# A change to a kernel

A Trainium2 kernel in Tile. Each change is traced through the code before it is run; then its result is given, and at the end why.

## The inputs

From the reference program:

~~~python
D_MODEL = 2048
BATCH = 1
SEQ = 256
DEPTH = 2
GRID_W = 64
CTX_LEN = 256
N_MIXERS = 4
NORM_EPS = 1e-6
POOL_WINDOWS = (2, 4, 8, 16)
POOL_GROUP = D_MODEL // len(POOL_WINDOWS)
NA_HEAD_DIM = 64
NA_HEADS = D_MODEL // NA_HEAD_DIM
NA_KH = 8
NA_KW = 16
ROPE_BASE = 10000.0
SG_CHUNK = 128
SG_WIDTH = D_MODEL
SG_GROUPS = 16
RW_HEAD_DIM = 64
RW_HEADS = D_MODEL // RW_HEAD_DIM
RW_DECAY_LORA = max(32, int(round(1.8 * D_MODEL ** 0.5 / 32)) * 32)
RW_ICLR_LORA = max(32, int(round(1.8 * D_MODEL ** 0.5 / 32)) * 32)
RW_GATE_LORA = max(32, int(round(0.6 * D_MODEL ** 0.8 / 32)) * 32)
RW_GN_EPS = 64e-5
D_FF = 5504
kernel_name = "hybrid_pool_natten_gmlp_rwkv7_dit"
~~~

The reference program's inputs, by name, type and shape:

~~~text
x: float32 [1, 256, 2048]
c: float32 [1, 2048]
ctx: float32 [1, 256, 2048]
c_ctx: float32 [2048]
norm1_g: float32 [2, 2048]
norm2_g: float32 [2, 2048]
w_mod: float32 [2, 2048, 12288]
b_mod: float32 [2, 12288]
ffn_w_gate: float32 [2, 2048, 5504]
ffn_w_up: float32 [2, 2048, 5504]
ffn_conv_w: float32 [2, 3, 5504]
ffn_conv_b: float32 [2, 5504]
ffn_w_down: float32 [2, 5504, 2048]
final_norm_g: float32 [2048]
pool_w: float32 [1, 4, 512, 512]
pool_b: float32 [1, 2048]
pool_scale: float32 [1, 2048]
na_w_qkv: float32 [1, 2048, 6144]
na_rpb: float32 [1, 32, 15, 31]
na_w_o: float32 [1, 2048, 2048]
sg_w_in: float32 [0, 2048, 4096]
sg_b_in: float32 [0, 4096]
sg_norm_g: float32 [0, 2048]
sg_w_s: float32 [0, 16, 128, 128]
sg_b_s: float32 [0, 16, 128]
sg_w_o: float32 [0, 2048, 2048]
rw_mu: float32 [0, 2, 6, 2048]
rw_w_rkv: float32 [0, 3, 2048, 2048]
rw_w0: float32 [0, 2, 2048]
rw_w1: float32 [0, 2, 2048, 96]
rw_w2: float32 [0, 2, 96, 2048]
rw_a0: float32 [0, 2, 2048]
rw_a1: float32 [0, 2, 2048, 96]
rw_a2: float32 [0, 2, 96, 2048]
rw_g1: float32 [0, 2048, 256]
rw_g2: float32 [0, 256, 2048]
rw_k_k: float32 [0, 2048]
rw_k_a: float32 [0, 2048]
rw_r_k: float32 [0, 32, 64]
rw_ln_g: float32 [0, 2048]
rw_ln_b: float32 [0, 2048]
rw_w_o: float32 [0, 2048, 2048]
~~~

## The kernel

This version passes the check below. Parts that the changes do not touch are left out, as marked.

~~~python
from contextlib import ExitStack
import numpy as np
import concourse.bass as bass
import concourse.tile as tile
from concourse import mybir
from concourse.masks import make_identity
from concourse._compat import with_exitstack
F32 = mybir.dt.float32
F32R = mybir.dt.float32r
AF = mybir.ActivationFunctionType
ALU = mybir.AluOpType
AX = mybir.AxisListType
PSUM = bass.MemoryType.PSUM
P = 128
D = 2048
KT = D // P
T = 256
F = 5504
NF = F // P
H = 32
W = 64
EPS = 1e-6
MASKED = -1.0e30
PAD = 8
POOL_WINDOWS = (2, 4, 8, 16)
NS = 8
NC = 6
LEAD = 18
RATE = 20
PMAX = 30
PACE = 3.5
NRH = 3
GATES = (16, 22)
_VEC = [
# ... lines 35 to 40 left out
_OFF = {}
# ... lines 42 to 45 left out
NVEC = _n
@with_exitstack
def kernel_body(ctx: ExitStack, tc: tile.TileContext, xT, cxT, wmod, wg, wu, wd, wp,
                         wq, wv, wo, vec, cc, rope, inv, strips, out):
    nc = tc.nc
    main = ctx.enter_context(tc.tile_pool(name="main", bufs=1))
    wst = ctx.enter_context(tc.tile_pool(name="wst", bufs=3))
    whp = ctx.enter_context(tc.tile_pool(name="whp", bufs=3))
    ap0 = ctx.enter_context(tc.tile_pool(name="ap0", bufs=1))
    pp = ctx.enter_context(tc.tile_pool(name="pp", bufs=1, space=PSUM))
    nbank = [None]
    def bank(tag, name):
        if tag == "d" and nbank[0] is not None:
            nbank[0] += 1
            if nbank[0] % 4 == 0:
                tag = "m"
        return pp.tile([P, 512], F32, tag=tag, bufs={"gu": 4, "d": 3, "m": 1}[tag], name=name)
    def flat(a):
        return a.rearrange("p s t -> p (s t)")
    vt = main.tile([P, NVEC], F32, name="vt")
    nc.sync.dma_start(vt, vec)
    def V(name):
        a, b = _OFF[name]
        return vt[:, a:b]
    ones = main.tile([P, P], F32, name="ones")
    nc.gpsimd.memset(ones, 1.0)
    minus_half = main.tile([P, 4], F32, name="minus_half")
    nc.gpsimd.memset(minus_half, -0.5)
    ident = main.tile([P, P], F32, name="ident")
    make_identity(nc, ident)
    sc2 = main.tile([P, KT, 2], F32, name="sc2")
    nc.sync.dma_start(sc2, cc)
    nc.scalar.activation(sc2, sc2, AF.Silu)
    hl = main.tile([P, KT, T], F32, name="hl")
# ... lines 80 to 82 left out
    RING = {"wst": 3, "wm": 2, "wa": 1}
    rooms = ["wst"] * 3 + ["wm"] * 2 + ["wa"]
    def lend(ks):
        rooms[:] = [r for r in rooms if r in RING or r in ks] + [k for k in ks if k not in rooms]
    def stage(name):
        r = rooms.pop(0)
        rooms.append(r)
        if r in RING:
            return wst.tile([P, 1024], F32, tag=r, bufs=RING[r], name=name)
        return ap0.tile([P, 1024], F32, tag=f"A{r}", name=name)
    LAST = [None]
    def load(src, cols, name):
        ts = []
        for j in range(0, cols, 1024):
            n = min(1024, cols - j)
            t = stage(f"{name}_{j}")
            LAST[0] = nc.sync.dma_start(t[:, :n], src(j, j + n)).ins
            ts.append((t, n))
        return ts
    def split(ts, name, share=0):
        parts = []
        for j, (t, n) in enumerate(ts):
            turn[0] += 1
            pools = [whp] * 3 + extra
            pool = pools[turn[0] % len(pools)]
            hi = pool.tile([P, 1024], F32R, tag="wh", name=f"{name}h{j}")
            lo = pool.tile([P, 1024], F32R, tag="wl", name=f"{name}l{j}")
            with ExitStack() as behind:
                for ins in hold:
                    behind.enter_context(tc.issue_after(ins))
                nc.scalar.copy(hi[:, :n], t[:, :n])
                eng = nc.gpsimd if share and turn[0] % share == 0 else nc.vector
                eng.tensor_tensor(lo[:, :n], t[:, :n], hi[:, :n].bitcast(F32), op=ALU.subtract)
            parts.append((hi, lo))
        return parts
    def ld(src, name, share=0):
        return split(load(lambda a, b: src[:, a:b], 2048, name), name, share)
    modT = {}
    both = (0, 1)
    def by_row(ps, at):
        return ps.rearrange("p (i j c) -> p i c j", i=4, j=4)[:, :, at : at + 2, :]
    def finish_mod(l, ch, mt):
        which, q = divmod(ch, 4)
        mt2 = flat(mt)
        nc.vector.tensor_tensor(mt2, mt2, V(f"bm_{l}")[:, 8 * ch : 8 * ch + 8], op=ALU.add)
        if which in (1, 4):
            nc.vector.scalar_tensor_tensor(mt2, mt2, 1.0, V(f"g{1 if which == 1 else 2}_{l}")[:, 8 * q : 8 * q + 8],
                                           op0=ALU.add, op1=ALU.mult)
        modT[l, ch] = mt
    def mod_pe(chs, sc, pool):
        ps = bank("m", f"mod{chs[0]}")
        for c, ch in enumerate(chs):
            for g in range(4):
                ts = load(lambda a, b: wmod[0, ch, g, :, a:b], 2048, f"wm0_{ch}_{g}")
                for j in range(4):
                    at = 32 * (4 * g + j) + 30 - 2 * c
                    nc.tensor.matmul(ps[32 * j : 32 * j + 32, :], sc[:, at : at + 32],
                                     ts[j // 2][0][:, 512 * (j % 2) : 512 * (j % 2) + 512],
                                     start=(c == 0 and g == 0), stop=(ch == chs[-1] and g == 3),
                                     tile_position=(0, 32 * j))
                if ch == chs[-1] and g == 3:
                    ev = pool.tile([P, 512], F32, tag="t2", name=f"modev{ch}")
# ... lines 145 to 147 left out
        with tc.high_priority() if ch in (0, 4, 8, 16) else ExitStack():
# ... lines 149 to 151 left out
            for c, ch in enumerate(chs):
                r = main.tile([P, 4, 2], F32, name=f"modT0_{ch}")
                nc.vector.tensor_reduce(out=r, in_=by_row(p2, 2 * c), axis=AX.X, op=ALU.add)
                finish_mod(0, ch, r)
    m0 = main.tile([P, 4, 4, 2], F32, name="modT0")
    for q in range(4):
        modT[0, 20 + q] = m0[:, q]
    m1 = main.tile([P, 24, 4, 2], F32, name="modT1")
    for ch in range(24):
        modT[1, ch] = m1[:, ch]
    def mod_pieces(pool):
        sums = pool.tile([P, 32, 16], F32, name="modr")
# ... lines 164 to 166 left out
        def fold(acc, at, name):
            t = f0.tile([P, 512], F32, tag="t2", name=f"modu_{name}")
            nc.vector.transpose(t, acc)
            ins = nc.vector.tensor_reduce(out=sums[:, at], in_=t.rearrange("p (k r) -> p k r", r=32), axis=AX.X,
                                          op=ALU.add)
            folded[:] = [ins.ins]
        tags = ["wm"] * 2
        def staged(name):
            tags.append(tags.pop(0))
            if tags[-1] == "macc":
                return pool.tile([P, 1024], F32, tag="macc", bufs=1, name=name)
            return wst.tile([P, 1024], F32, tag="wm", bufs=RING["wm"], name=name)
        def sums_of(name):
            return wst.tile([P, 1024], F32, tag="wa", bufs=1, name=name).rearrange("p (s n) -> p s n", s=2)
# ... lines 181 to 211 left out
        def second_gates():
# ... lines 213 to 228 left out
            for k in range(0, KT, 2):
# ... lines 230 to 235 left out
                yield 1.5
            tags.append("macc")
        def spread(lo, n, c, name):
            with tc.high_priority():
# ... lines 240 to 260 left out
    def M(l, which, k, s):
        return modT[l, which * 4 + k // 4][:, k % 4, s : s + 1]
    class Norm:
        def __init__(self, streams, pool, name, ends=1):
            self.streams, self.pool, self.name, self.ends = streams, pool, name, ends
            self.n = T * len(streams)
            self.acc = None
            self.last = []
        def add(self, h_of, k):
            sq = self.pool.tile([P, 512], F32, tag="t2", name=f"{self.name}q{k}")
            with self.urgent(k):
                for s in self.streams:
                    nc.scalar.activation(sq[:, T * s : T * s + T], h_of(s)[:, k, :], AF.Square)
                if k >= KT - self.ends:
                    self.last.append(sq)
                elif self.acc is None:
                    self.acc = sq
                else:
                    nc.vector.tensor_tensor(self.acc[:, : self.n], self.acc[:, : self.n], sq[:, : self.n], op=ALU.add)
        def urgent(self, k):
            return tc.high_priority() if self.ends > 1 and k >= KT - self.ends - 1 else ExitStack()
        def totals(self):
            nj = self.n // P
            sqs = [self.acc] + self.last
            na = len(sqs)
            ps = bank("d", f"{self.name}s")
            for i, sq in enumerate(sqs):
# ... lines 288 to 290 left out
            v = main.tile([P, 4], F32, name=f"{self.name}v")[:, :nj]
# ... lines 292 to 294 left out
        def power(self, v):
            nc.gpsimd.tensor_tensor(v, v, minus_half[:, : v.shape[1]], op=ALU.pow)
        def spread(self, v, js, pb):
            dg = self.pool.tile([P, 512], F32, tag="t2", name=f"{self.name}d{js[0]}")
            for i, j in enumerate(js):
                nc.vector.tensor_scalar(dg[:, P * i : P * i + P], ident, v[:, j : j + 1], None, op0=ALU.mult)
            n = P * len(js)
            nc.tensor.matmul(pb[:, :n], ones, dg[:, :n], start=True, stop=True)
            return pb
        def rstd(self):
            v = self.totals()
            self.power(v)
            return self.spread(v, range(self.n // P), bank("d", f"{self.name}b"))
        def each(self):
            with tc.high_priority():
                v = self.totals()
                for i in range(0, self.n // P, 2):
                    self.power(v[:, i : i + 2])
                return [self.spread(v, range(i, i + 2), bank("d", f"{self.name}b{i}")) for i in range(0, self.n // P, 2)]
    A = {}
    def normalise(l, which, h_of, streams, rstd, pool, ks=range(KT), keep=A):
        for k in ks:
            a = ap0.tile([P, 2, 2, T], F32R, tag=f"A{k}", name=f"A{k}_{l}_{which}")
            y = pool.tile([P, 2, T], F32, tag="t2", name=f"nrm{l}{which}{k}")
            for s in streams:
# ... lines 320 to 322 left out
                nc.scalar.activation(a[:, 0, s, :], y[:, s], AF.Identity, bias=M(l, which, k, s))
                if l == 0 and k % 2 and k < 12:
                    nc.scalar.activation(y[:, s], y[:, s], AF.Identity, bias=M(l, which, k, s))
                    nc.gpsimd.tensor_tensor(a[:, 1, s, :], y[:, s], a[:, 0, s, :].bitcast(F32), op=ALU.subtract)
# ... lines 327 to 329 left out
            keep[k] = a
            if l == 1 and k == 1:
                hold[:] = [ins.ins]
    chunks = [list(range(f, min(f + 4, NF))) for f in range(0, NF, 4)]
    v_first = []
    with ExitStack() as ph0:
        p0 = ph0.enter_context(tc.tile_pool(name="p0", bufs=1, reuse_waits="tile"))
        f0 = ph0.enter_context(tc.tile_pool(name="f0", bufs=6, reuse_waits="tile"))
        hc = p0.tile([P, KT, T], F32, name="hc")
        away = ph0.enter_context(tc.tile_pool(name="away", bufs=1, space=bass.MemoryType.DRAM))
        home = [away.tile([P, 4, 2, T], F32, name=f"home{g}") for g in range(4)]
        def h_of(s):
            return hc if s else hl
        def act_tile(name, dt):
            return f0.tile([P, 2, 512], dt, tag="act", bufs=7, name=name)
        PART = {}
        wsh = p0.tile([P, 2, NS, 2], F32, name="wsh")
        def late(f):
            res = []
            for q in range(2):
# ... lines 350 to 352 left out
                else:
                    with ExitStack() as now:
                        if f == NC:
                            now.enter_context(tc.high_priority())
                        r = f0.tile([P, 512], F32, tag="t2", name=f"late{f}_{q}")
                        nc.vector.tensor_tensor(r, HELD[f, q], late_norm[0], op=ALU.mult)
                for s in both:
                    v = r[:, T * s : T * s + T]
                    nc.scalar.activation(v, v, AF.Identity, bias=wsh[:, q, f, s : s + 1])
                res.append(r)
            return res
        def gate0(f, pg, pu):
            g1 = f0.tile([P, 2, T], F32, tag="t2", name=f"g1_{f}")
# ... lines 366 to 371 left out
            sg = f0.tile([P, 512], F32, tag="t2", name=f"sg_{f}")
            nc.scalar.activation(sg, flat(g1), AF.Silu)
            nc.vector.tensor_tensor(sg, sg, pu, op=ALU.mult)
            if f == NS - 1:
                a = mp.tile([P, 2, 512], F32R, tag="macc", bufs=1, name=f"act_{f}")
# ... lines 377 to 384 left out
        HELD = {}
        late_norm = []
        with ExitStack() as phs:
            st = phs.enter_context(tc.tile_pool(name="st", bufs=2, reuse_waits="tile"))
            sc = st.tile([P, 32 * KT + 30], F32, bufs=1, name="sc")
# ... lines 390 to 398 left out
            rs1 = st.tile([P, 512], F32, bufs=1, name="rs1")
            nc.scalar.copy(rs1, pr)
            n2 = Norm(both, p0, "n2")
            n2.acc = p0.tile([P, 512], F32, name="n2acc")
            nc.gpsimd.memset(n2.acc, 0.0)
            n2.pool = f0
            WP = T + 2 * PAD
            pads = []
            for j in range(2):
                t = st.tile([P, 2, WP], F32, bufs=1, name=f"pad{j}")
                nc.gpsimd.memset(t, 0.0)
                pads.append(t)
            shs = []
            for j in range(2):
                t = st.tile([P, 158], F32, bufs=1, name=f"sh{j}")
                nc.gpsimd.memset(t, 0.0)
                shs.append(t)
            READY = set()
            shifted = []
            added = []
            def shifts(g):
                READY.add(g)
                v = shs[g % 2][:, 30:].rearrange("p (k c) -> p k c", c=32)
                shifted[:] = [nc.vector.tensor_copy(v[:, :, 0:2], modT[0, 12 + g]).ins]
            def mods():
                for g in range(4):
                    for chs in ([g, 4 + g], [8 + g], [16 + g], [12 + g]) if g else ([4], [0], [8], [16], [12]):
                        yield from mod_pe(chs, sc, f0)
                    shifts(g)
            pump0 = mods()
            done = [0]
            def need(n):
                while done[0] < n:
                    next(pump0, None)
                    done[0] += 1
            STEPS = (9, 9, 9, 9, 13, 13, 17, 17)
            def windows(pad, win, name):
                src, w = pad, 1
                while w < win:
                    n = WP - 2 * w + 1
                    if w == 1:
                        dst = st.tile([P, 2, WP], F32, tag="ws", name=name)[:, 0 : pad.shape[1]]
                    nc.vector.tensor_tensor(dst[:, :, :n], src[:, :, :n], src[:, :, w : w + n], op=ALU.add)
                    src, w = dst, 2 * w
                return src, PAD - win // 2
            def pooled(pf, pad, inv_t, win, name):
                src, o = windows(pad, win, name)
                for s in both:
                    nc.gpsimd.tensor_tensor(pf[:, s, :], src[:, s, o : o + T], inv_t, op=ALU.mult)
                nc.vector.tensor_tensor(pf, pf, pad[:, :, PAD : PAD + T], op=ALU.subtract)
            def parts_of(pf, k):
                ph = ap0.tile([P, 2, 2, T], F32R, tag=f"A{k}", name=f"ph{k}")
                nc.scalar.copy(ph[:, 0], pf)
                nc.vector.tensor_tensor(ph[:, 1], pf, ph[:, 0].bitcast(F32), op=ALU.subtract)
                return ph
            def pool_mm(ps, parts, pa, i, m):
                hi, lo = parts[i // 2]
                c = 512 * (i % 2) + P * m
                rh, rl = flat(pa[i][:, 0]), flat(pa[i][:, 1])
                nc.tensor.matmul(ps, hi[:, c : c + P], rh, start=(i == 0), stop=False)
                nc.tensor.matmul(ps, hi[:, c : c + P], rl, start=False, stop=False)
                nc.tensor.matmul(ps, lo[:, c : c + P], rh, start=False, stop=(i == 3))
            def mixer(g):
                win = POOL_WINDOWS[g]
                inv_t = st.tile([P, T], F32, bufs=1, tag="inv", name=f"inv{g}")
                nc.sync.dma_start(inv_t, inv[:, g, :])
                gsc = st.tile([P, 8], F32, bufs=1, name=f"gsc{g}")
                gbi = st.tile([P, 8], F32, bufs=1, name=f"gbi{g}")
                pa = []
                banks = []
                if g == 0:
                    z = ap0.tile([P, 1024], F32, tag="A6", name="z")[:, 0:T]
                    one = pads[1][:, 0:1]
                    nc.gpsimd.memset(one[:, :, PAD : PAD + T], 1.0)
                    src, o = windows(one, win, "wz")
                    nc.vector.tensor_tensor(z, src[:, 0, o : o + T], inv_t, op=ALU.mult)
                    nc.vector.tensor_scalar(z, z, -1.0, None, op0=ALU.add)
                    pfs = []
                    for k in range(4):
                        if k % 2 == 0:
                            room = ap0.tile([P, 2, 2, T], F32, tag=f"A{4 + k // 2}", name=f"pf{k}")
                        pad = pads[k % 2]
                        for s in both:
                            nc.vector.tensor_tensor(pad[:, s, PAD : PAD + T], h_of(s)[:, k, :], rs1[:, T * s : T * s + T],
                                                    op=ALU.mult)
                        pfs.append(room[:, k % 2])
                        pooled(pfs[k], pad, inv_t, win, f"ws{k}")
                    yield
                    parts = ld(wp[0], "wp0")
                    yield
                    for k in range(4):
                        for s in both:
                            v = pfs[k][:, s, :]
                            nc.scalar.activation(v, v, AF.Copy, scale=M(0, 1, k, s))
                            nc.vector.scalar_tensor_tensor(v, z, M(0, 0, k, s), v, op0=ALU.mult, op1=ALU.add)
                        pa.append(parts_of(pfs[k], k))
                    yield
                    banks = [bank("gu", f"pm0_{m}") for m in range(4)]
                    for i in range(4):
                        for m in range(4):
                            pool_mm(banks[m], parts, pa, i, m)
                for i in range(4 if g else 0):
                    k = 4 * g + i
                    pad = pads[k % 2]
                    y = f0.tile([P, 2, T], F32, tag="t2", name=f"py{k}")
                    for s in both:
                        nc.vector.scalar_tensor_tensor(y[:, s], h_of(s)[:, k, :], M(0, 1, k, s), rs1[:, T * s : T * s + T],
                                                       op0=ALU.mult, op1=ALU.mult)
                        nc.scalar.activation(pad[:, s, PAD : PAD + T], y[:, s], AF.Identity, bias=M(0, 0, k, s))
                    pf = f0.tile([P, 2, T], F32, tag="t2", name=f"pf{k}")
                    pooled(pf, pad, inv_t, win, f"ws{k}")
                    pa.append(parts_of(pf, k))
                    if i == 3:
                        parts = ld(wp[g], f"wp{g}")
                    yield
                nc.vector.tensor_tensor(gsc, modT[0, 8 + g].rearrange("p i s -> p (i s)"), V("ps")[:, 8 * g : 8 * g + 8],
                                        op=ALU.mult)
                nc.vector.tensor_tensor(gbi, gsc, V("pb")[:, 8 * g : 8 * g + 8], op=ALU.mult)
                for m in range(4):
                    if banks:
                        ps = banks[m]
                    else:
                        ps = bank("d", f"pm{g}_{m}")
                        for i in range(4):
                            pool_mm(ps, parts, pa, i, m)
                    k = 4 * g + m
                    y = f0.tile([P, 2, T], F32, tag="t2", name=f"pz{k}")
                    for s in both:
                        j = 2 * m + s
                        v = ps[:, T * s : T * s + T]
                        if g == 0 and s == 0:
                            nc.vector.tensor_scalar(y[:, s], v, gsc[:, j : j + 1], gbi[:, j : j + 1],
                                                    op0=ALU.mult, op1=ALU.add)
                        else:
                            nc.scalar.activation(y[:, s], v, AF.Identity, scale=gsc[:, j : j + 1], bias=gbi[:, j : j + 1])
                        eng = nc.vector if g == 0 and s == 0 else nc.gpsimd
                        eng.tensor_tensor(h_of(s)[:, k, :], h_of(s)[:, k, :], y[:, s], op=ALU.add)
                    if g:
                        n2.add(h_of, k)
                    if m % 2:
                        yield
                for i in range(4):
                    k = 4 * g + i
                    a = ap0.tile([P, 2, 2, T], F32R, tag=f"A{k}", name=f"Ad{k}")
                    for s in both:
                        nc.scalar.activation(a[:, 0, s, :], h_of(s)[:, k, :], AF.Copy, scale=M(0, 4, k, s))
                        nc.vector.scalar_tensor_tensor(a[:, 1, s, :], h_of(s)[:, k, :], M(0, 4, k, s),
                                                       a[:, 0, s, :].bitcast(F32), op0=ALU.mult, op1=ALU.subtract)
                    A[k] = a
                    if i == 1:
                        yield
                yield
                for m in range(0 if g else 4):
                    n2.add(h_of, m)
                yield
            sums = []
            def early_shifts(g, c, sh, ts):
                pw = bank("d", f"pw{g}_{c}")
                for i in range(4):
                    at = 32 * i + 30 - 2 * c
                    for jj, (t, n) in enumerate(ts):
                        w = t.rearrange("p (f c) -> p f c", c=512)
                        nc.tensor.matmul(pw[32 * i : 32 * i + 32, 256 * jj : 256 * jj + 256], sh[:, at : at + 32],
                                         w[:, :, P * i : P * i + P], start=True, stop=True, tile_position=(0, 32 * i))
                if (g, c) == (0, 0):
                    sums[:] = [act_tile("shsum", F32)[:, 0]]
                    nc.scalar.copy(sums[0], pw)
                    return
                old = sums[0]
                if (g, c) == (3, 0):
                    sums[0] = flat(st.tile([P, 2, WP], F32, tag="ws", name="shlast"))[:, 0:512]
                nc.vector.tensor_tensor(sums[0], old, pw, op=ALU.add)
            def partial(g, sh, between):
                step = 0
                c = 0
                for fa in range(0, NS, 4):
                    for q, (nm, wsrc) in enumerate((("g", wg), ("u", wu))):
                        if step:
                            ahead.clear()
                        if ahead:
                            ts, parts = ahead
                        else:
                            ts = load(lambda a, b: wsrc[0, fa + a // 512 : fa + b // 512, :, 512 * g : 512 * g + 512]
                                      .rearrange("f p c -> p f c"), 2048, f"wc{nm}{g}_{fa}")
                            parts = split(ts, f"wc{nm}{g}_{fa}")
                        for j in range(4):
                            f = fa + j
                            between(2 * step)
                            if j == (3 if fa == 0 and q == 0 else 0):
                                need(20 * g + 21)
                                assert g in READY
                                early_shifts(g, c, sh, ts)
                            if f >= NC:
                                if g == 0:
                                    HELD[f, q] = bank("gu", f"c{nm}_{f}")
                                ps = HELD[f, q]
                                first, final = g == 0, g == 3
                            else:
                                ps = bank("d", f"c{nm}{g}_{f}")
                                first = final = True
                            hi, lo = parts[j // 2]
                            for i in range(4):
                                o = 512 * (j % 2) + P * i
                                xh, xl = flat(A[4 * g + i][:, 0]), flat(A[4 * g + i][:, 1])
                                nc.tensor.matmul(ps, hi[:, o : o + P], xh, start=(first and i == 0), stop=False)
                                nc.tensor.matmul(ps, hi[:, o : o + P], xl, start=False, stop=False)
                                ins = nc.tensor.matmul(ps, lo[:, o : o + P], xh, start=False, stop=(final and i == 3))
                                if i == 1:
                                    between(2 * step + 1)
                            step += 1
                            first_tile.append(ins.ins)
                            if f >= NC:
                                continue
                            if g == 0:
                                if q == 0:
                                    PART[f] = act_tile(f"part{f}", F32)
                                nc.scalar.copy(PART[f][:, q], ps)
                            else:
                                ins = nc.vector.tensor_tensor(PART[f][:, q], PART[f][:, q], ps, op=ALU.add)
                                if g == 3:
                                    added.append(ins.ins)
                        c += 1
                        if g < 3 or q == 0:
                            continue
                        p2 = bank("d", f"pt{fa}")
                        for i in range(4):
                            nc.tensor.transpose(p2[:, P * i : P * i + P], sums[0][:, P * i : P * i + P], ident)
                        for qq in range(2):
                            nc.vector.tensor_reduce(out=wsh[:, qq, fa : fa + 4, :], in_=by_row(p2, fa + 2 * qq), axis=AX.X,
                                                    op=ALU.add)
            lend(range(7, KT))
            ahead = []
            first_tile = []
            first = mix = mixer(0)
            for n in (0, 8, 11, 13, 17, 17, 17):
                need(n)
                if n == 17 and not ahead:
                    ahead.append(load(lambda a, b: wg[0, a // 512 : b // 512, :, 0:512].rearrange("f p c -> p f c"), 2048,
                                      "wcg0_0"))
                elif len(ahead) == 1:
                    ahead.append(split(ahead[0], "wcg0_0"))
                next(mix)
            rstd = None
            BACK = {(2, 31): range(4, 8), (3, 9): range(8, 12), (3, 17): ()}
            for g in range(4):
                lend((range(8, KT), [*range(12, KT), *range(4)], range(8), range(4, 12))[g])
                mix = mixer(g + 1) if g < 3 else None
                todo = [20 * g + 20 + n for n in STEPS] if g < 3 else []
                last = [14]
                F = {}
                rstd = n2.acc
                def between(half):
                    if g or half > 1:
                        with tc.issue_after(first_tile[0]) if (g, half) == (0, 2) else ExitStack():
                            need(min(20 * g + LEAD + RATE * (half + 1) // 32, 20 * g + LEAD + PMAX))
                    if (g, half) == (0, 4):
                        next(first)
                    if (g, half) in BACK:
                        lend(BACK[g, half])
                    if g == 3 and half == NRH:
                        n2.total = n2.totals()
                        n2.power(n2.total)
                    if g == 3 and half == NRH + 1:
                        nc.scalar.copy(rstd, n2.spread(n2.total, range(4), bank("d", "n2b")))
                        late_norm.append(rstd)
                    if todo and done[0] > todo[0] and half >= last[0] + 2:
                        last[0] = half
                        todo.pop(0)
                        next(mix)
                    k = (half - NRH - 1) // 2
                    if g == 3 and 0 <= k < 12 and (half - NRH) % 2:
                        with ExitStack() as behind:
                            for ins in shifted + added[-2:-1]:
                                behind.enter_context(tc.issue_after(ins))
                            normalise(0, 3, h_of, both, rstd, f0, range(k, k + 1), keep=F)
                    e = (half - 14) // 2
                    if g == 3 and half % 2 == 0 and 0 <= e < 8:
                        with tc.issue_after(LAST[0]):
                            nc.sync.dma_start(home[e // 2][:, :, e % 2], h_of(e % 2)[:, 4 * (e // 2) : 4 * (e // 2) + 4, :])
                    if g == 3 and half in GATES:
                        e = GATES.index(half)
                        acts[e], _ = gate0(e, *late(e))
                partial(g, shs[g % 2], between)
                for n in todo:
                    need(n)
                    next(mix)
            need(81)
            nbank[0] = 0
            A.update(F)
        whx = ph0.enter_context(tc.tile_pool(name="whx", bufs=1, reuse_waits="tile"))
        mp = ph0.enter_context(tc.tile_pool(name="mp", bufs=1, reuse_waits="tile"))
        quad = mp.tile([P, 4, 32], F32, name="quad")
        extra.append(whx)
        pieces = mod_pieces(mp)
        owed = [0.0]
        scaled = [False]
        kept = [False]
        unscaled = [3]
        def part():
            cost = next(pieces, 1e9)
            if cost == "scaled":
                scaled[0] = True
            elif cost == "kept":
                kept[0] = unscaled[0] > 0
            else:
                owed[0] -= cost
        def pump():
            rooms[:] = ["wst"] * 3
            owed[0] += PACE
            while owed[0] > 0.0 and not kept[0]:
                part()
        def gu_mm(ps, parts, ks):
            for k in ks:
                hi, lo = parts[k // 8]
                c = P * (k % 8)
                xh, xl = flat(A[k][:, 0]), flat(A[k][:, 1])
                nc.tensor.matmul(ps, hi[:, c : c + P], xh, start=(k == 0), stop=False)
                nc.tensor.matmul(ps, hi[:, c : c + P], xl, start=False, stop=False)
                nc.tensor.matmul(ps, lo[:, c : c + P], xh, start=False, stop=(k == KT - 1))
        def gu0(f):
            res = []
            both_parts = []
            for nm, wsrc in (("g", wg), ("u", wu)):
                parts = ld(wsrc[0, f], f"w{nm}0_{f}")
                if f > NS:
                    pump()
                ps = bank("gu", f"{nm}0_{f}")
                gu_mm(ps, parts, range(12 if f == NS else KT))
                res.append(ps)
                both_parts.append(parts)
            for ps, parts in zip(res, both_parts) if f == NS else ():
                gu_mm(ps, parts, range(12, KT))
            return res
        n3 = Norm(both, f0, "n3", 2)
        def down0(c, fs, acts, after=None):
            n = len(fs)
            last = c == len(chunks) - 1
            while c > 2 and not scaled[0]:
                part()
            for mg in range(4):
                parts = split(load(lambda a, b: wd[0, mg, :, fs[0] + a // 512 : fs[0] + b // 512, :], 512 * n, f"wd0_{c}_{mg}"),
                              f"wd0_{c}_{mg}")
                if c > 0:
                    pump()
                for m in range(4):
                    ps = bank("d", f"d0_{c}_{mg}_{m}")
                    for i in range(n):
                        hi, lo = parts[i // 2]
                        o = 512 * (i % 2) + P * m
                        xh, xl = acts[i]
                        nc.tensor.matmul(ps, hi[:, o : o + P], xh, start=(i == 0), stop=False)
                        nc.tensor.matmul(ps, hi[:, o : o + P], xl, start=False, stop=False)
                        nc.tensor.matmul(ps, lo[:, o : o + P], xh, start=False, stop=(i == n - 1))
                    k = 4 * mg + m
                    if last:
                        with n3.urgent(k):
                            for s in both:
                                nc.vector.scalar_tensor_tensor(h_of(s)[:, k, :], ps[:, T * s : T * s + T], M(0, 5, k, s),
                                                               h_of(s)[:, k, :], op0=ALU.mult, op1=ALU.add)
                        n3.add(h_of, k)
                    else:
                        y = f0.tile([P, 2, T], F32, tag="t2", name=f"dy{c}_{k}") if c else None
                        for s in both:
                            v = ps[:, T * s : T * s + T]
                            if c == 0:
                                nc.scalar.copy(h_of(s)[:, k, :], v)
                                continue
                            if scaled[0]:
                                nc.scalar.activation(y[:, s], v, AF.Copy, scale=M(0, 5, k, s))
                            else:
                                nc.scalar.copy(y[:, s], v)
                            nc.gpsimd.tensor_tensor(h_of(s)[:, k, :], h_of(s)[:, k, :], y[:, s], op=ALU.add)
                if after is not None:
                    after()
            unscaled[0] -= 1
            kept[0] = kept[0] and unscaled[0] > 0
        r6 = late(NC)
        normalise(0, 3, h_of, both, rstd, f0, range(12, KT))
        res = gu0(NS)
        acts[NC], sg = gate0(NC, *r6)
        rest = [e for e in range(NS) if e not in acts]
        def more():
            e = rest.pop(0) if rest else None
            if e is not None:
                acts[e], _ = gate0(e, *late(e))
        while rest and rest[0] < 4:
            more()
        down0(0, chunks[0], [acts[f] for f in chunks[0]], more)
        while rest:
            more()
        acts[NS], sg = gate0(NS, *res)
        for c, fs in enumerate(chunks):
            if c < 2:
                continue
            fs = [f for f in fs if f > NS]
            for f in fs:
                acts[f], sg = gate0(f, *gu0(f))
            down0(c - 1, chunks[c - 1], [acts[f] for f in chunks[c - 1]])
        prev = (len(chunks) - 1, chunks[-1], [acts[f] for f in chunks[-1]])
        down0(*prev)
        for _ in pieces:
            pass
        rooms.extend(["wm"] * 2 + ["wa"])
        extra.clear()
        rstd = [r[:, 0:T] for r in n3.each()]
        _values(bank, nc, ld, A, wv, 0, lambda ks: normalise(1, 0, h_of, both, rstd, f0, ks), v_first)
        hold.clear()
    tail = _attention(tc, ap0, bank, ld, A, M, hl, wq, wv, wo, rope, strips, ident, v_first)
    with ExitStack() as ph2:
        f1 = ph2.enter_context(tc.tile_pool(name="f1", bufs=8, reuse_waits="tile"))
        whx = ph2.enter_context(tc.tile_pool(name="whx1", bufs=3, reuse_waits="tile"))
        extra.extend([whx] * 3)
        def h_lat(s):
            return hl
        n4 = Norm((0,), f1, "n4", 2)
        for k in range(KT):
            n4.add(h_lat, k)
        rstd = n4.each()[0]
        B = {}
        def norm_b(ks):
            for k in ks:
                a = ap0.tile([P, 2, 2, T], F32R, tag=f"A{k}", name=f"B{k}")[:, 0]
                y = f1.tile([P, 512], F32, tag="t2", name=f"nrmB{k}")[:, 0:T]
                nc.vector.scalar_tensor_tensor(y, hl[:, k, :], M(1, 4, k, 0), rstd[:, 0:T], op0=ALU.mult, op1=ALU.mult)
                nc.scalar.activation(a[:, 0], y, AF.Identity, bias=M(1, 3, k, 0))
                if k % 2:
                    z = f1.tile([P, 512], F32, tag="t2", name=f"nrmBz{k}")[:, 0:T]
                    nc.scalar.activation(z, y, AF.Identity, bias=M(1, 3, k, 0))
                    nc.gpsimd.tensor_tensor(a[:, 1], z, a[:, 0].bitcast(F32), op=ALU.subtract)
                else:
                    ins = nc.vector.scalar_tensor_tensor(a[:, 1], y, M(1, 3, k, 0), a[:, 0].bitcast(F32),
                                                         op0=ALU.add, op1=ALU.subtract)
                B[k] = a
                if k == 9:
                    hold[:] = [ins.ins]
        def gu1(f):
            res = []
            pre = None
            if f == 0:
                pre = [load(lambda a, b: w[1, f][:, a:b], 2048, f"w{nm}1_{f}") for nm, w in (("g", wg), ("u", wu))]
                for q, ts in enumerate(pre):
                    first = split(ts[:1], f"w{q}1_{f}_0")
                    hold[:] = [tail]
                    pre[q] = first + split(ts[1:], f"w{q}1_{f}_1")
                    hold.clear()
                norm_b(range(KT))
            elif f == 2:
                hold.clear()
            for q, (nm, wsrc) in enumerate((("g", wg), ("u", wu))):
                parts = pre[q] if pre else ld(wsrc[1, f], f"w{nm}1_{f}", 2 if f % 4 > 1 else 0)
                ps = bank("gu", f"{nm}1_{f}")
                for j, (hi, lo) in enumerate(parts):
# ... lines 851 to 853 left out
                    for k in range(8 * j, 8 * j + 8):
                        c = P * (k % 8)
                        nc.tensor.matmul(ps[:, T:], lo[:, c : c + P], B[k][:, 0], start=False, stop=(k == KT - 1))
                res.append(ps)
            return res
        def gate1(f, banks):
            res = []
            for nm, ps in zip("gu", banks):
                e = f1.tile([P, 512], F32, tag="t2", name=f"e{nm}_{f}")[:, 0:T]
                nc.scalar.copy(e, ps[:, T:])
                nc.vector.tensor_tensor(e, e, ps[:, :T], op=ALU.add)
                res.append(e)
            pg, pu = res
            g1 = f1.tile([P, 512], F32, tag="t2", name=f"g1b_{f}")[:, 0:T]
# ... lines 868 to 872 left out
            sg = f1.tile([P, 512], F32, tag="t2", name=f"sgb_{f}")[:, 0:T]
            nc.scalar.activation(sg, g1, AF.Silu)
            nc.vector.tensor_tensor(sg, sg, pu, op=ALU.mult)
            a = f1.tile([P, 2, T], F32R, tag="act", bufs=8, name=f"actb_{f}")
# ... lines 877 to 879 left out
        def final_gain(k):
            nc.scalar.activation(hl[:, k, :], hl[:, k, :], AF.Copy, scale=V("fg")[:, k : k + 1])
        n5 = Norm((0,), f1, "n5", 2)
        def down1(c, fs, acts, after=None):
            n = len(fs)
            last = c == len(chunks) - 1
            for mg in range(4):
                parts = split(load(lambda a, b: wd[1, mg, :, fs[0] + a // 512 : fs[0] + b // 512, :], 512 * n, f"wd1_{c}_{mg}"),
                              f"wd1_{c}_{mg}")
                for m in range(4):
# ... lines 890 to 911 left out
                    else:
                        y = f1.tile([P, 2, T], F32, tag="t2", name=f"dy1_{c}_{k}")
                        nc.scalar.activation(flat(y), ps, AF.Copy, scale=M(1, 5, k, 0))
                        for q in range(2):
                            nc.gpsimd.tensor_tensor(hl[:, k, :], hl[:, k, :], y[:, q], op=ALU.add)
                    if after is not None and 4 * mg + m == 1:
                        after()
        prev = None
        for c, fs in enumerate(chunks):
            acts = []
            def gate(f, banks):
                acts.append(gate1(f, banks))
            for f in fs:
                banks = gu1(f)
                if prev is None or f != fs[-1]:
                    gate(f, banks)
            if prev is not None:
                down1(*prev, lambda: gate(f, banks))
            prev = (c, fs, acts)
# ... lines 931 to 934 left out
        rs = f1.tile([P, 2, T], F32, tag="t2", name="rs5")
# ... lines 936 to 944 left out
def _values(bank, nc, ld, A, wv, g, before, pv):
    pv.extend(bank("gu", f"v{g}_{i}") for i in range(4))
    for kg in range(4):
        parts = ld(wv[g, kg], f"wv{g}_{kg}")
        if before is not None:
            before(range(4 * kg, 4 * kg + 4))
        for i in range(4):
# ... lines 952 to 961 left out
def _attention(tc, ap0, bank, ld, A, M, hl, wq, wv, wo, rope, strips, ident, v_first):
    nc = tc.nc
    def hi_of(k):
        return A[k][:, 0].rearrange("p s t -> p (s t)")
    def lo_of(k):
        return A[k][:, 1].rearrange("p s t -> p (s t)")
    with ExitStack() as es:
        op = es.enter_context(tc.tile_pool(name="op", bufs=1, reuse_waits="tile"))
        at = es.enter_context(tc.tile_pool(name="at", bufs=2, reuse_waits="tile"))
        rp = op.tile([P, 2, T], F32, name="rp")
        nc.sync.dma_start(rp, rope)
        sts = []
        for j in range(2):
            t = op.tile([P, 10 * W], F32, name=f"strip{j}")
            nc.gpsimd.memset(t, 0.0)
            sts.append(t)
        qzs = []
        for j in range(2):
            t = op.tile([P, 2, T], F32R, name=f"qz{j}")
            nc.gpsimd.memset(t.bitcast(F32), 0.0)
            qzs.append(t)
        O = {}
        perm = list(range(16, 32)) + list(range(16))
        def rot(x, name):
            sh = at.tile([P, T], F32, tag="rot", bufs=1, name=name)
            nc.vector.stream_shuffle(sh, x, perm)
            nc.gpsimd.tensor_tensor(sh, sh, rp[:, 1, :], op=ALU.mult)
            nc.vector.tensor_tensor(x, x, rp[:, 0, :], op=ALU.mult)
            nc.vector.tensor_tensor(x, x, sh, op=ALU.add)
        def v_group(g):
            if g == 0:
                pv = v_first
            else:
                pv = []
                _values(bank, nc, ld, A, wv, g, None, pv)
            v = at.tile([P, 4, 512], F32, tag="v", name=f"vt{g}")
            for i in range(4):
                nc.scalar.copy(v[:, i, :], pv[i])
            return v
        KEYS = {}
        def kq_tile(m):
# ... lines 1003 to 1013 left out
            kt = at.tile([P, 512], F32, tag="kt", bufs=1, name=f"kt{m}")
            nc.scalar.copy(kt, ps)
            rot(kt[:, :T], f"rk{m}")
            ks = at.tile([P, 2, 512], F32R, tag="ks", name=f"ks{m}")
# ... lines 1018 to 1032 left out
            qt = at.tile([P, T], F32, tag="qt", bufs=1, name=f"qt{m}")
# ... lines 1034 to 1036 left out
            qd = at.tile([P, 2, T], F32R, tag="qd", name=f"qd{m}")
# ... lines 1038 to 1045 left out
        def scores(m, b, r):
# ... lines 1047 to 1059 left out
            sb = at.tile([P, 512], F32, tag="sb", bufs=3, name=f"sb{h}_{r}")
            nm = at.tile([P, 1], F32, tag="nm", name=f"nm{h}_{r}")
# ... lines 1062 to 1064 left out
            sm = at.tile([P, 1], F32, tag="sm", name=f"sm{h}_{r}")
# ... lines 1066 to 1069 left out
        def turned(m, b, r, sb, pt):
            pT = bank("d", f"pT{2 * m + b}_{r}")
            for j in range(4):
                nc.tensor.transpose(pT[:, P * j : P * j + P], sb[:, P * j : P * j + P], ident)
            nc.vector.tensor_copy(pt[:, :, P * r : P * r + P], pT.rearrange("p (j q) -> p j q", j=4))
        def attend(m, v, vc):
            pts = [None, None]
            def finish():
                po = bank("d", f"o{m}")
                for j in range(4):
                    for b in range(2):
                        c = vc + 64 * b
                        nc.tensor.matmul(po[64 * b : 64 * b + 64, :T], v[:, j, c : c + 64], pts[b][:, j, :],
                                         start=(j == 0), stop=(j == 3), tile_position=(0, 64 * b))
                O[m] = op.tile([P, T], F32, name=f"O{m}")
                nc.scalar.copy(O[m], po[:, :T])
            probs = {}
            for i in range(6):
                if i == 1 and ending:
                    ending.pop()()
                if 2 <= i:
                    b, r = divmod(i - 2, 2)
                    if r == 0:
                        pts[b] = at.tile([P, 4, T], F32, tag="pt", name=f"pt{2 * m + b}")
# ... lines 1094 to 1098 left out
                if i == 5:
                    ending.append(finish)
                yield
        ending = []
        queue = []
        def step():
            while queue:
                try:
                    next(queue[0])
                    return
                except StopIteration:
                    queue.pop(0)
        for g in range(4):
            v = v_group(g)
            for j in range(4):
                m = 4 * g + j
                for i, _ in enumerate(kq_tile(m)):
                    if i == 4 and m:
                        queue.append(attend(m - 1, *prev))
                    step()
                prev = v, P * j
        queue.append(attend(KT - 1, *prev))
        X = {}
        def x_tile(k):
            a = ap0.tile([P, 2, 2, T], F32R, tag=f"A{k}", name=f"oA{k}")[:, 0]
            nc.scalar.copy(a[:, 0], O[k])
            nc.vector.tensor_tensor(a[:, 1], O[k], a[:, 0].bitcast(F32), op=ALU.subtract)
            X[k] = a
# ... lines 1127 to 1140 left out
        def o_end(ps, m):
            for q in range(1 if m == KT - 1 else 2):
                ins = nc.vector.scalar_tensor_tensor(hl[:, m, :], ps[:, T * q : T * q + T], M(1, 2, m, 0), hl[:, m, :],
                                                     op0=ALU.mult, op1=ALU.add)
            return ins.ins
# ... lines 1146 to 1149 left out
        for m in range(2):
            parts = ld(wo[m], f"wo{m}")
            ps = bank("gu", f"op{m}")
            early.append((ps, parts))
            for ks in (range(4), range(4, 8), range(8, 12), range(12, KT - 2)):
                o_mm(ps, parts, ks)
                if len(ks) == 4:
                    step()
        while queue:
# ... lines 1159 to 1164 left out
        for m in range(KT):
            if m < len(early):
                o_end(early[m][0], m)
                continue
# ... lines 1169 to 1175 left out
def _cm(v):
    v = np.asarray(v)
    v = v.reshape(v.shape[:-1] + (v.shape[-1] // P, P))
    return np.moveaxis(v, -1, 0)
# ... lines 1180 to 1189 left out
    inv = np.zeros((P, 4, T), np.float32)
# ... lines 1191 to 1195 left out
def _strips(rpb):
    col = np.arange(W)
    start = np.clip(col - 8, 0, W - 16)
    ok = (col[None, :] >= start[:, None]) & (col[None, :] < start[:, None] + 16)
    dc = np.clip(col[None, :] - col[:, None], -15, 15) + 15
    dr = np.arange(6)[None, :] + 5 - np.arange(2)[:, None]
    s = rpb[:, dr[:, None, :, None], dc[None, :, None, :]]
    s = np.where(ok[None, None, :, None, :], s, np.float32(MASKED))
    return np.ascontiguousarray(s.reshape(H, P, 6 * W))
def kernel(**inputs):
    import concourse.bacc as _bacc
    from concourse.bass_utils import run_bass_kernel_spmd as _run
    I = {k: np.asarray(v) for k, v in inputs.items()}
    asc = np.ascontiguousarray
    rope, inv = _tables()
    vec = np.zeros((P, NVEC), np.float32)
    def put(name, a):
        s, e = _OFF[name]
        vec[:, s:e] = a.reshape(P, e - s)
    def twice(v):
        return np.repeat(_cm(v).reshape(P, -1, 1), 2, axis=2)
# ... lines 1217 to 1226 left out
    def cols(w):
        n = w.shape[-1] // P
        return asc(w.reshape(KT, P, n, P).transpose(2, 1, 0, 3)).reshape(n, P, KT * P)
    def groups(w):
        n = w.shape[-1] // 512
        return asc(w.reshape(4, 4, P, n, 512).transpose(3, 0, 2, 1, 4)).reshape(n, 4, P, 2048)
# ... lines 1233 to 1247 left out
    aps = {k: nc.dram_tensor(k, a.shape, mybir.dt.from_np(a.dtype), kind="ExternalInput").ap() for k, a in arrays.items()}
    out = nc.dram_tensor("out", (P, KT, T), F32, kind="ExternalOutput").ap()
# ... lines 1250 to 1255 left out
~~~

## The check

Each version is built for the chip and then run in the instruction-level simulator with its race detector on. The run must end, and the outputs must be finite and agree with the reference within bounds. A version can fail by a data race, a semaphore race, a deadlock, NaN or inf, wrong values, a read of memory that it has not written, or a refusal by the build. The simulator fills memory that was never written with NaN and refuses most reads of bytes that still belong to an earlier tile. Tile gives a tile its slot at its first write; tiles of one tag take their slots in the order in which the code first writes them, while other ready work may be reordered; a deadlock over slots is found when the kernel is built. The race detector takes semaphore waits and drains, with what follows from them, as order. Queue order serves between TensorE's matmuls and transposes, except in the row-tile case below; on another engine it does not order a compute instruction's write after an earlier compute instruction's read, whatever the distance. It also counts as data races, when nothing orders them, two engines on one PSUM bank and 32-partition quadrant, reads included; two matmuls from different row tiles of one tiling mode into one bank and quadrant; and two Pool instructions in which different Q7 cores both read or both write the same 16 partitions, the cores being counted from each operand's start partition. A wait on an engine's compute instruction covers its earlier compute instructions. Most reads of SBUF or PSUM bytes last written under another tensor's name are refused, padding included.

## Change 1, to the kernel above

~~~diff
--- before.py
+++ after.py
@@ -631,12 +631,12 @@
             first_tile = []
             first = mix = mixer(0)
             for n in (0, 8, 11, 13, 17, 17, 17):
-                need(n)
                 if n == 17 and not ahead:
+                    need(15)
                     ahead.append(load(lambda a, b: wg[0, a // 512 : b // 512, :, 0:512].rearrange("f p c -> p f c"), 2048,
                                       "wcg0_0"))
-                elif len(ahead) == 1:
                     ahead.append(split(ahead[0], "wcg0_0"))
+                need(n)
                 next(mix)
             rstd = None
             BACK = {(2, 31): range(4, 8), (3, 9): range(8, 12), (3, 17): ()}
~~~

### Trace

1. The diff has one hunk, in the loop `for n in (0, 8, 11, 13, 17, 17, 17)`.
   - `need(n)` moves below the `if`.
   - `need(15)` is added inside the `n == 17 and not ahead` branch.
   - `split(ahead[0], "wcg0_0")` moves from the following trip into the same branch, and its `elif` goes.
   - Touched: the room rotation in `stage` (tags wst, wm, wa, A7 to A15), the whp tags wh and wl, and the order of mod steps 16 and 17 against the prefetch. No shape, index, PSUM bank or explicit semaphore changes.

2. Control flow by hand.
   - n=0, 8, 11, 13: `ahead` is empty and n is not 17, so `need(n)` and `next(mix)` run as before.
   - First 17: done goes 13 to 15, then load, split, done to 17, fifth `next(mix)`.
   - Second and third 17: `ahead` has two entries, `need(17)` does nothing, and the sixth and seventh `next(mix)` run.
   - `ts, parts = ahead` in `partial` still unpacks a load and its parts, and `if step: ahead.clear()` still applies.

3. Does a mixer step read a `modT` entry before it is written?
   - Each channel takes four generator steps; `for chs in ([4], [0], [8], [16], [12])` puts channel 16 in steps 13 to 16, and its finish is met by step 17 at the latest if it follows the fourth yield (part of `mod_pe` is left out).
   - The fourth `next(mix)` (n=13) emits all `pool_mm` calls and runs to the yield at m=1; the fifth does m=2 and 3; the sixth reads `M(0, 4, k, s)`, which is modT[0, 16].
   - Every `next(mix)` still follows the same `need(n)`, so this closes on the moved line `need(n)`.

4. Can the earlier split starve wh or wl? `whp` has bufs=3. `ld(wp[0], "wp0")` holds two slots, the prefetch takes the third, then needs the slot of wp0's first part. Its readers are the `pool_mm` matmuls, traced in the fourth `next(mix)`, before the split. They wait on `parts_of` results and wp0, nothing from the prefetch. The order of wh allocations (wp0, wcg0_0, the next weights) is unaltered. No cycle.

5. Which rooms does the prefetch take now? After `lend(range(7, KT))` there are 15: wst x3, wm x2, wa, A7 to A15. The left-out lines could have rotated them; taking no rotation, 15 mod loads and wp0 make 32 stages. The prefetch is stages 32 and 33, rooms 2 and 3: wst and wm. Earlier it was 36 and 37: A7 and A8. Step 16 now takes wm and wa, step 17 A7 and A8.

6. The raw prefetch tiles stay live until `early_shifts(g, c, sh, ts)` at j=3. Does a load traced earlier need their slots?
   - `lend(range(8, KT))` drops A7, leaving the order A9 to A15, wst x3, wm x2, wa, A8.
   - `between` calls for 19, 20, 21 and up to 22 steps: at half=6, 18 + 20*7//32 = 22, before `early_shifts`.
   - Steps 18 to 22 make ten stages: A9 to A15, then three wst. The third wst is step 22's second half. The prefetch holds one of three wst slots, so it must take a slot freed by step 21's or 22's earlier tile, or wait for the prefetch's release.

7. Does that wait close a cycle? If the slot comes from step 21's tile, its matmuls precede and release it. If it must be the prefetch's, the step-22 load waits for `early_shifts`. Those matmuls read `sh`, written by `shifts(0)` in step 21, the already loaded `ts`, and a "d" bank. None depends on step 22, whose matmuls go to the "m" bank. They are ready work and may be placed before the blocked matmul. The `issue_after(first_tile[0])` block covers only half=2, steps up to 19, behind a matmul that itself needs nothing from them. The suspicion costs time at worst.

8. The second wm use comes at step 23, and `between(7)` runs inside the matmul loop, after `early_shifts`. That tile closes directly.

9. A7 now carries a step-17 mod tile, and mixer(1) later writes ph7 there. The mod matmuls reading that tile are traced by step 17, before `mixer(1)` starts, so the release precedes.

10. Who writes the bytes the split reads? The `nc.sync.dma_start(t[:, :n], ...)` in `load`, on the preceding line and under the same tile; Tile tracks that write-to-read dependency. The subtraction stays SBUF to SBUF, on VectorE because share=0.

11. No arithmetic order changes. The riskiest new access is the prefetch's occupancy of a wst slot across step 22; it closes on `early_shifts` needing only step 21's `shifts` and loaded `ts`. The forecast is a pass, with a residual chance of a slot deadlock.

Verdict before the run: it passes the check (chance of passing: 85 in 100).

### Result

The version passed the check. It also gave the right result on a Trainium2 chip.

## Why change 1 passed

A near version deadlocked:

~~~text
DeadlockException: Deadlock detected!
Tile wm0_12_3_1024_618 (needed by I-619, InstDMACopy from kernel.py::99) is waiting for a slot of tag 'A14' of pool 'ap0' (bufs=1); all of that tag's slots are held by wcg0_0_0_428.
Tile inv2_1623 (needed by I-1624, InstDMACopy from kernel.py::464) is waiting for a slot of tag 'inv' of pool 'st' (bufs=1); all of that tag's slots are held by inv1_918.
Tile wm0_1_0_0_644 (needed by I-645, InstDMACopy from kernel.py::99) is waiting for a slot of tag 'A15' of pool 'ap0' (bufs=1); all of that tag's slots are held by wcg0_0_1024_430.
[cut]
~~~

From that version to this one:

~~~diff
--- before.py
+++ after.py
@@ -632,10 +632,10 @@
             first = mix = mixer(0)
             for n in (0, 8, 11, 13, 17, 17, 17):
-                if len(ahead) == 1:
+                if n == 17 and not ahead:
+                    need(15)
+                    ahead.append(load(lambda a, b: wg[0, a // 512 : b // 512, :, 0:512].rearrange("f p c -> p f c"), 2048,
+                                      "wcg0_0"))
                     ahead.append(split(ahead[0], "wcg0_0"))
                 need(n)
-                if n == 13:
-                    ahead.append(load(lambda a, b: wg[0, a // 512 : b // 512, :, 0:512].rearrange("f p c -> p f c"), 2048,
-                                      "wcg0_0"))
                 next(mix)
             rstd = None
~~~

The place that could most easily break is the room that the raw `wcg0_0` tiles occupy until `early_shifts`. Those matmuls read `sh`, which `shifts(0)` writes after channel 12, mod steps 17 to 20. If a load of those steps needs the prefetch's room, a cycle closes.

In the near version the load follows `need(13)`: 26 mod stages plus two for wp0 put the tiles at stages 28 and 29 (from 0), rooms 13 and 14 of 15, which are A14 and A15. Step 20's second half returns to A14: exactly "wm0_12_3_1024_618 ... held by wcg0_0_0_428". That load feeds `modT[0, 12]`, which `shifts(0)` needs before `early_shifts` can release A14. `wm0_1_0_0_644` on A15 is step 21; the `inv` line is likely a consequence.

Here `need(15)` gives stages 32 and 33, a wst and a wm slot. Steps 18 to 20 use A9 to A14. Step 16 takes wm's other slot and wa. After it the tag wst returns only in steps 21 and 22, wm in step 23, and `shifts(0)` needs none of those loads. The rule comes from the code and the message: a slot stays held until its last reader, and that reader must not depend on a load waiting for the slot.

The trace in hindsight. Steps 5 to 8 decided it: rooms counted, the reuse found, and the dependence of `early_shifts` stopped before step 22. 

Step 6 dwells on step 22, whereas the loads of steps 17 to 20, which feed `shifts(0)`, are dangerous; its list A9 to A15 shows none of 18 to 20 in the prefetch's rooms, and step 5 puts step 17 in A7 and A8.

Step 5 assumed no earlier rotation by left-out lines; the near version's A14 and A15 match that count exactly. Step 3's finish of channel 16 rested partly on left-out `mod_pe`. The pass settles the residual slot doubt for this version, and the chip run gave the right result.

To carry over. When a prefetch moves within a rotating set of rooms, count the stages to its slots and find the next load on each; check that the tile's last reader does not depend on that load.
